# A change to a kernel

A Trainium2 kernel in Tile for eight cores. Each change is traced through the code before it is run; then its result is given, and at the end why.

## The inputs

From the reference program:

~~~python
D_MODEL = 2048
BATCH = 1
SEQ = 512
DEPTH = 1
W_CONV = D_MODEL // 2
CONV_GROUPS = 8
W_MLSTM = D_MODEL - W_CONV
N_HEADS_M = 4
HEAD_DIM_M = W_MLSTM // N_HEADS_M
CONV_WIDTH = 3
CHUNK = 64
D_FF = 5632
LN_EPS = 1e-5
HEAD_NORM_EPS = 1e-6
N_IN = 3 * W_CONV + 4 * W_MLSTM + 2 * N_HEADS_M
kernel_name = "hybrid_shortconv_mlstm_convffn_deepnorm"
_drawn_inputs = setup_float32
def setup_float32(seed: int = 0) -> dict:
    key = jax.random.key(0)
    ks = jax.random.split(key, 16)
    beta = (8 * DEPTH) ** -0.25
    nrm = jax.random.normal
    x = nrm(ks[0], (BATCH, SEQ, D_MODEL), jnp.float32)
    col_scale = jnp.ones((N_IN,), jnp.float32)
    col_scale = col_scale.at[2 * W_CONV:3 * W_CONV].set(beta)
    col_scale = col_scale.at[3 * W_CONV + 2 * W_MLSTM:3 * W_CONV + 3 * W_MLSTM].set(beta)
    w_in = nrm(ks[1], (DEPTH, D_MODEL, N_IN), jnp.float32) * (D_MODEL ** -0.5) * col_scale
    b_i = 0.1 * nrm(ks[2], (DEPTH, N_HEADS_M), jnp.float32)
    b_f = jnp.linspace(3.0, 6.0, N_HEADS_M, dtype=jnp.float32) + 0.1 * nrm(ks[3], (DEPTH, N_HEADS_M), jnp.float32)
    b_gates = jnp.concatenate([b_i, b_f], axis=-1)
    w_sc_conv = nrm(ks[4], (DEPTH, CONV_WIDTH, W_CONV), jnp.float32) * (CONV_WIDTH ** -0.5)
    mh_gain = 1.0 + 0.02 * nrm(ks[5], (DEPTH, W_MLSTM), jnp.float32)
    w_out = nrm(ks[6], (DEPTH, D_MODEL, D_MODEL), jnp.float32) * (D_MODEL ** -0.5) * beta
    ln1_g = 1.0 + 0.02 * nrm(ks[7], (DEPTH, D_MODEL), jnp.float32)
    ln1_b = 0.02 * nrm(ks[8], (DEPTH, D_MODEL), jnp.float32)
    w_up = nrm(ks[9], (DEPTH, D_MODEL, 2 * D_FF), jnp.float32) * (D_MODEL ** -0.5)
    w_ffn_conv = nrm(ks[10], (DEPTH, CONV_WIDTH, 2 * D_FF), jnp.float32) * (CONV_WIDTH ** -0.5)
    b_ffn_conv = 0.02 * nrm(ks[11], (DEPTH, 2 * D_FF), jnp.float32)
    w_down = nrm(ks[12], (DEPTH, D_FF, D_MODEL), jnp.float32) * (D_FF ** -0.5) * beta
    ln2_g = 1.0 + 0.02 * nrm(ks[13], (DEPTH, D_MODEL), jnp.float32)
    ln2_b = 0.02 * nrm(ks[14], (DEPTH, D_MODEL), jnp.float32)
    return {"x": x, "w_in": w_in, "b_gates": b_gates, "w_sc_conv": w_sc_conv,
            "mh_gain": mh_gain, "w_out": w_out, "ln1_g": ln1_g, "ln1_b": ln1_b,
            "w_up": w_up, "w_ffn_conv": w_ffn_conv, "b_ffn_conv": b_ffn_conv,
            "w_down": w_down, "ln2_g": ln2_g, "ln2_b": ln2_b}
def setup_float32(seed=0):
    import zlib
    import numpy as np
    out = dict(_drawn_inputs(seed))
    spreads = {}
    factors = {'mh_gain': 21.367,
     'ln1_g': 2.709,
     'ln1_b': 2.721,
     'b_ffn_conv': 6.774,
     'ln2_g': 7.7,
     'ln2_b': 7.74}
    for name, (base, spread) in spreads.items():
        noise = np.random.default_rng([zlib.crc32(name.encode()), seed]).standard_normal(out[name].shape)
        drawn = base * np.exp(spread * noise) if base else spread * noise
        out[name] = __import__('jax').numpy.asarray(drawn.astype(out[name].dtype))
    for name, factor in factors.items():
        out[name] = (out[name] * factor).astype(out[name].dtype)
    return out
def setup_inputs():
    return {k: jnp.asarray(v).astype(jnp.bfloat16) for k, v in setup_float32(0).items()}
~~~

## The kernel

This version passes the check below.

~~~python
from concourse import bass, mybir
from concourse.libnrt import (
    PhysicalAddress,
    TRN2_NUM_CORES_PER_NODE,
    get_dma_mask_from_physical,
    logical_to_physical_core_id,
)
S = 512
D = 2048
FF = 5632
ALPHA = 2.0 ** 0.25
LN_EPS = 1e-5
HN_EPS = 1e-6
GROUPS = [list(range(8))]
NODE = TRN2_NUM_CORES_PER_NODE
def input_shard_spec():
    c = ("core_a", "core_b", "hbm")
    return {
        "w_out": (None, None, c),
        "w_down": (None, None, c),
        "w_sc_conv": (None, None, c),
        "mh_gain": (None, c),
        "ln2_g": (None, c),
        "ln2_b": (None, c),
    }
def _partners(node_id_4):
    phys = [logical_to_physical_core_id(lg, node_id_4, trn_type="TRN2") for lg in range(NODE)]
    out = {}
    for lg, p in enumerate(phys):
        q = phys[lg ^ 1]
        out[p] = (q, get_dma_mask_from_physical(p, q))
    return out
def kernel(tc, ins, outs):
    nc = tc.nc
    bf = mybir.dt.bfloat16
    f32 = mybir.dt.float32
    A = mybir.ActivationFunctionType
    M = mybir.AluOpType
    E = mybir.EngineType
    ds = bass.ds
    pid = nc.partition_id()
    x, w_in, w_up, w_dn, w_out = ins["x"], ins["w_in"], ins["w_up"], ins["w_down"], ins["w_out"]
    same = _partners(0) == _partners(1)
    ctxs = []
    def enter(c):
        v = c.__enter__()
        ctxs.append(c)
        return v
    P = enter(tc.sbuf_pool(name="per", bufs=1))
    PS = enter(tc.psum_pool(name="ps", bufs=6))
    PT = enter(tc.psum_pool(name="pt", bufs=2))
    def mm_tile():
        return PS.tile([128, 512], f32, name="mm", tag="mm")
    CA = 256
    wua = P.tile([128, 2, 8, 2, CA], bf, name="wua")
    wub = P.tile([128, 2, 8, 2, 704 - CA], bf, name="wub")
    wuh = P.tile([128, 2, 8, 2, 64], bf, name="wuh")
    zg = [P.tile([128, 8, S], bf, name=f"zg{j}") for j in range(2)]
    prm = P.tile([128, 128], bf, name="prm")
    pf = P.tile([128, 80], f32, name="pf")
    gb = P.tile([128, 16, 2], bf, name="gb")
    own = P.tile([128, 2, 2], f32, name="own")
    idb = P.tile([128, 128], bf, name="idb")
    idf = P.tile([128, 128], f32, name="idf")
    onesf = P.tile([128, 128], f32, name="onesf")
    triu = P.tile([128, 128], f32, name="triu")
    mhalf = P.tile([128, 4], f32, name="mhalf")
    l2g = P.tile([128, 256], bf, name="l2g")
    l2b = P.tile([128, 256], bf, name="l2b")
    zb = P.tile([128, 2, S], bf, name="zb")
    x1a = P.tile([128, 2, S], bf, name="x1a")
    rbc = P.tile([128, S], f32, name="rbc")
    nbc = P.tile([128, S], f32, name="nbc")
    GB = P.tile([128, 11, 2], f32, name="GB")
    stg = P.tile([128, 8, 8], f32, name="stg")
    junk = P.tile([1, 4], f32, name="junk")
    early_cm = tc.sbuf_pool(name="early", bufs=1)
    EP = early_cm.__enter__()
    w1_cm = tc.sbuf_pool(name="wk1", bufs=2)
    W = w1_cm.__enter__()
    xT = EP.tile([128, 16, S], bf, name="xT")
    wo = EP.tile([128, 16, 256], bf, name="wo")
    ycv = EP.tile([128, 8, S], bf, name="ycv")
    yml = EP.tile([128, 8, S], bf, name="yml")
    mqk = EP.tile([128, 2, S], bf, name="mqk")
    pqk = EP.tile([128, 2, S], bf, name="pqk")
    vall = EP.tile([128, 2, 4, 128], bf, name="vall")
    onesb = EP.tile([128, 1], bf, name="onesb")
    win = EP.tile([128, 16, 7, 128], bf, name="win")
    wg = EP.tile([128, 16, 8], bf, name="wg")
    warm = EP.tile([128, S], bf, name="warm")
    head = pid // 2
    enter(tc.manual_schedule())
    nc.vector.memset(warm[:], 0.0)
    wir = w_in[0, :, 0:7168].rearrange("(k p) (j c) -> p k j c", p=128, j=7)
    def load_win(k0, kn, j):
        nc.sync.dma_start(out=win[:, k0:k0 + kn, j, :], in_=wir[:, k0:k0 + kn, j, ds(pid * 128, 128)])
    nc.gpsimd.memset(prm[:], 0.0)
    for c in range(4):
        for k in range(4 * c, 4 * c + 4):
            e = nc.sync if k % 4 == 1 else nc.scalar
            e.dma_start_transpose(out=xT[:, k, :], in_=x[0, :, k * 128:(k + 1) * 128])
        for j in (3, 4, 5):
            load_win(4 * c, 4, j)
        if c == 0:
            nc.sync.dma_start(out=wg[:], in_=w_in[0, :, 7168:7176].rearrange("(k p) c -> p k c", p=128))
    nc.vector.memset(onesf[:], 1.0)
    nc.vector.memset(mhalf[:], -0.5)
    nc.vector.memset(onesb[:], 1.0)
    nc.vector.memset(junk[:], 0.0)
    nc.scalar.activation(junk[:, 0:1], junk[:, 0:1], A.Softplus)
    q = nc.gpsimd
    nc.gpsimd.affine_select(out=idf[:], in_=onesf[:], pattern=[[1, 128]], compare_op=M.is_equal,
                            fill=0.0, base=0, channel_multiplier=-1)
    nc.gpsimd.affine_select(out=triu[:], in_=onesf[:], pattern=[[1, 128]], compare_op=M.is_ge,
                            fill=0.0, base=0, channel_multiplier=-1)
    bgt = P.tile([128, 8], bf, name="bgt")
    bg = P.tile([128, 2], f32, name="bg")
    q.dma_start(out=bgt[:], in_=ins["b_gates"][0:1, :].broadcast_to([128, 8]))
    wfc, bfc = ins["w_ffn_conv"], ins["b_ffn_conv"]
    q.dma_start(out=prm[44:47, :], in_=ins["w_sc_conv"][0])
    q.dma_start(out=prm[47:48, :], in_=ins["mh_gain"][0:1, :])
    q.dma_start(out=prm[48:64, :], in_=ins["ln1_g"][0].rearrange("(j c) -> j c", c=128))
    q.dma_start(out=prm[64:80, :], in_=ins["ln1_b"][0].rearrange("(j c) -> j c", c=128))
    for h, base in ((0, 0), (1, FF)):
        for t in range(3):
            q.dma_start(out=prm[h * 15 + t * 5:h * 15 + t * 5 + 5, :],
                        in_=wfc[0, t, ds(pid * 704 + base, 640)].rearrange("(j c) -> j c", c=128))
        q.dma_start(out=prm[30:33, h * 64:h * 64 + 64], in_=wfc[0, :, ds(pid * 704 + base + 640, 64)])
        q.dma_start(out=prm[33 + 5 * h:38 + 5 * h, :],
                    in_=bfc[0, ds(pid * 704 + base, 640)].rearrange("(j c) -> j c", c=128))
        q.dma_start(out=prm[43:44, h * 64:h * 64 + 64], in_=bfc[0:1, ds(pid * 704 + base + 640, 64)])
    q.dma_start(out=l2g[:], in_=ins["ln2_g"][0:1, :].broadcast_to([128, 256]))
    q.dma_start(out=l2b[:], in_=ins["ln2_b"][0:1, :].broadcast_to([128, 256]))
    nc.vector.tensor_copy(idb[:], idf[:])
    wt = PS.tile([128, S], f32, name="mm", tag="mm")
    for _ in range(6):
        nc.tensor.matmul(wt[:], lhsT=warm[:, 0:128], rhs=warm[:], start=True, stop=True)
    for j in (1, 2, 0, 6):
        for c in range(2):
            load_win(8 * c, 8, j)
    wor = w_out[0].rearrange("(k p) c -> p k c", p=128)
    for k in range(0, 16, 4):
        nc.sync.dma_start(out=wo[:, k:k + 4, :], in_=wor[:, k:k + 4, :])
    wur = w_up[0].rearrange("(r j p) f -> p j r f", j=2, p=128)
    def load_up(t, c0, cn, j, st_):
        for r in range(0, 8, st_):
            for h, base in ((0, 0), (1, FF)):
                nc.sync.dma_start(out=t[:, j, r:r + st_, h, :],
                                  in_=wur[:, j, r:r + st_, ds(pid * 704 + base + c0, cn)])
    load_up(wua, 0, CA, 0, 2)
    load_up(wua, 0, CA, 1, 2)
    load_up(wub, CA, 704 - CA, 0, 1)
    cc_cm = tc.collective(replica_groups=GROUPS,
                          shared_outs=[ycv[:], yml[:], zg[0][:], zg[1][:], pqk[:], vall[:], stg[:]], sems=7)
    qp, kp, vp = mm_tile(), mm_tile(), mm_tile()
    gp = PT.tile([128, 4, 8], f32, name="tp", tag="tp")
    nc.tensor.matmul(gp[:].rearrange("p b c -> p (b c)"), lhsT=warm[:, 0:128], rhs=warm[:, 0:32], start=True, stop=False)
    for k in range(16):
        for t, j in ((qp, 3), (kp, 4), (vp, 5)):
            nc.tensor.matmul(t[:], lhsT=win[:, k, j, :], rhs=xT[:, k, :], start=(k == 0), stop=(k == 15))
        for b in range(4):
            nc.tensor.matmul(gp[:, b, :], lhsT=xT[:, k, b * 128:(b + 1) * 128], rhs=wg[:, k, :],
                             start=False, stop=(k == 15 and b == 3))
    vT = W.tile([128, S], bf, name="vT", bufs=1)
    gs = W.tile([128, 4, 8], f32, name="gs", bufs=1)
    nc.scalar.mul(mqk[:, 0, :], qp[:], 1.0 / 16.0)
    nc.vector.tensor_copy(vT[:], vp[:])
    nc.vector.tensor_copy(bg[:, 0:1], bgt[:, ds(head, 1)])
    nc.vector.tensor_scalar(bg[:, 1:2], bgt[:, ds(head + 4, 1)], -1.0, None, op0=M.mult)
    nc.vector.tensor_copy(gs[:], gp[:])
    nc.scalar.copy(mqk[:, 1, :], kp[:])
    def proj(j, mids={}):
        t = mm_tile()
        for k in range(16):
            if k in mids:
                mids[k]()
            nc.tensor.matmul(t[:], lhsT=win[:, k, j, :], rhs=xT[:, k, :], start=(k == 0), stop=(k == 15))
        return t
    xdone = W.tile([128, 16], bf, name="xdone", bufs=1)
    nc.gpsimd.tensor_copy(xdone[:], xT[:, :, 0])
    cc = cc_cm.__enter__()
    sems = cc.sems
    npeer = bin(_partners(0)[0][1]).count("1")
    def pair_send(dst_ap, src_ap, sem):
        for arm in tc.SwitchCoreId([E.Pool], n=NODE if same else 4 * NODE):
            dst, mask = _partners(arm.node_id_4 & 1)[arm.pa.phys]
            pa = PhysicalAddress.from_phys(dst)
            cc.remote_dma(dst_ap, src_ap, remote_sem=sem, pid=pa.pnc, routing_id=pa.rid, dma_engine_mask=mask)
        cc.wait_inc(sem, npeer, acquire=[dst_ap])
    pair_send(pqk[:], mqk[:], sems[0])
    sp_ = W.tile([128, 4], f32, name="sp_", bufs=1)
    pre = W.tile([128, 4], f32, name="pre", bufs=1)
    acol = W.tile([128, 4], f32, name="acol", bufs=1)
    nF = W.tile([128, 4], f32, name="nF", bufs=1)
    dga = W.tile([128, 4, 128], f32, name="dga", bufs=1)
    Mb = W.tile([128, S], f32, name="Mb", bufs=1)
    nc.scalar.activation(sp_[:], gs[:, :, ds(head + 4, 1)].rearrange("p b o -> p (b o)"), A.Softplus, scale=-1.0, bias=bg[:, 1:2])
    nc.scalar.activation(junk[:, 0:1], junk[:, 0:1], A.Exp)
    nc.vector.memset(pre[:, 0:1], 0.0)
    nc.vector.tensor_tensor_scan(pre[:, 1:4], sp_[:, 0:3], sp_[:, 0:3], 0.0, op0=M.add, op1=M.bypass)
    vtp = PT.tile([128, S], bf, name="tp", tag="tp")
    Fp = PT.tile([128, 4], f32, name="tp", tag="tp")
    def mid_v():
        for b in range(4):
            nc.tensor.transpose(vtp[:, b * 128:(b + 1) * 128], vT[:, b * 128:(b + 1) * 128], idb[:])
    def mid_F():
        nc.tensor.matmul(Fp[:], lhsT=triu[:], rhs=sp_[:], start=True, stop=False)
        nc.tensor.matmul(Fp[:], lhsT=onesf[:], rhs=pre[:], start=False, stop=True)
        nc.vector.scalar_tensor_tensor(acol[:], gs[:, :, ds(head, 1)].rearrange("p b o -> p (b o)"), bg[:, 0:1], Fp[:],
                                       op0=M.add, op1=M.add)
        for b in range(4):
            nc.vector.tensor_scalar(dga[:, b, :], idf[:], acol[:, b:b + 1], None, op0=M.mult)
        nc.vector.tensor_copy(nF[:], Fp[:])
        nc.vector.tensor_copy(vall[:, 0], vtp[:].rearrange("p (b e) -> p b e", b=4))
    abp = mm_tile()
    def mid_ab():
        for b in range(4):
            nc.tensor.matmul(abp[:, b * 128:(b + 1) * 128], lhsT=onesf[:], rhs=dga[:, b, :], start=True, stop=True)
        nc.vector.tensor_tensor_scan(Mb[:], abp[:], dga[:].rearrange("p b c -> p (b c)"), 0.0, op0=M.max, op1=M.bypass)
    ccp = proj(1, {4: mid_v, 6: mid_F, 13: mid_ab})
    pair_send(vall[:, 1], vall[:, 0], sems[6])
    cc_sb = W.tile([128, S], bf, name="ccsb", bufs=1)
    nc.scalar.copy(cc_sb[:], ccp[:])
    Dms = []
    for b in range(4):
        n = S - 128 * b
        Dm = W.tile([128, n], f32, name=f"Dm{b}", bufs=1)
        nc.scalar.activation(Dm[:, 0:n], Mb[:, b * 128:S], A.Exp, bias=acol[:, b:b + 1], scale=-1.0)
        nc.gpsimd.affine_select(out=Dm[:, 0:128], in_=Dm[:, 0:128], pattern=[[1, 128]], compare_op=M.is_ge,
                                fill=0.0, base=0, channel_multiplier=-1)
        Dms.append(Dm)
    mx = W.tile([128, 4, 128], f32, name="mx", tag="fa", bufs=3)
    emn = W.tile([128, 4], f32, name="emn", bufs=1)
    nc.gpsimd.tensor_tensor(mx[:], Mb[:].rearrange("p (b c) -> p b c", b=4), idf[:].unsqueeze(1).to_broadcast([128, 4, 128]), op=M.mult)
    ptp = PT.tile([128, 80], bf, name="tp", tag="tp")
    def mid_p():
        nc.tensor.transpose(ptp[:], prm[0:80, :], idb[0:80, 0:80])
        nc.scalar.copy(pf[:], ptp[:])
    chp = proj(2, {8: mid_p})
    nc.gpsimd.tensor_copy(gb[:].rearrange("p k two -> p two k"), pf[:, 48:80].rearrange("p (two k) -> p two k", two=2))
    nc.gpsimd.tensor_copy(own[:, 0, :], pf[:, ds(48 + 2 * pid, 2)])
    nc.gpsimd.tensor_copy(own[:, 1, :], pf[:, ds(64 + 2 * pid, 2)])
    ch = W.tile([128, S + 2], bf, name="ch", bufs=1)
    nc.gpsimd.memset(ch[:, 0:2], 0.0)
    sps = [mm_tile(), mm_tile(), mm_tile()]
    spo = [sps[0][:, 0:512], sps[1][:, 0:384], sps[2][:, 0:256], sps[2][:, 256:384]]
    for b in range(4):
        nc.tensor.matmul(spo[b], lhsT=mqk[:, 1, b * 128:(b + 1) * 128], rhs=mqk[:, 0, b * 128:S], start=True, stop=False)
        nc.tensor.matmul(spo[b], lhsT=pqk[:, 1, b * 128:(b + 1) * 128], rhs=pqk[:, 0, b * 128:S], start=False, stop=True)
    nc.vector.tensor_tensor(ch[:, 2:S + 2], chp[:], cc_sb[:], op=M.mult)
    t0 = W.tile([128, S], f32, name="t0", tag="fa", bufs=3)
    t1 = W.tile([128, S], f32, name="t1", tag="fa", bufs=3)
    nc.scalar.activation(t0[:], ch[:, 2:S + 2], A.Copy, scale=pf[:, 46:47])
    ST = []
    for b in range(4):
        n = S - 128 * b
        st = W.tile([128, n], bf, name=f"st{b}", bufs=1)
        nc.vector.tensor_tensor(st[:, 0:n], spo[b], Dms[b][:, 0:n], op=M.mult)
        ST.append(st)
    nc.vector.scalar_tensor_tensor(t1[:], ch[:, 1:S + 1], pf[:, 45:46], t0[:], op0=M.mult, op1=M.add)
    nc.vector.scalar_tensor_tensor(t0[:], ch[:, 0:S], pf[:, 44:45], t1[:], op0=M.mult, op1=M.add)
    xo = W.tile([128, 2, S], bf, name="xo", bufs=1)
    nc.gpsimd.tensor_copy(xo[:], xT[:, ds(pid * 2, 2), :])
    xg = W.tile([128, 2, S], f32, name="xg", bufs=1)
    for j in range(2):
        nc.gpsimd.tensor_scalar(xg[:, j, :], xo[:, j, :], own[:, 0, j:j + 1], ALPHA, op0=M.mult, op1=M.mult)
    mc = W.tile([128, 4], f32, name="mc", bufs=1)
    nc.vector.tensor_reduce(mc[:], mx[:], axis=mybir.AxisListType.X, op=M.add)
    nc.vector.tensor_tensor(mc[:], nF[:], mc[:], op=M.subtract)
    nc.scalar.activation(emn[:], mc[:], A.Exp)
    hg2 = W.tile([128, 1], f32, name="hg2", bufs=1)
    nc.vector.tensor_scalar(hg2[:], pf[:, 47:48], 0.5, None, op0=M.mult)
    hn = W.tile([128, 4, 128], bf, name="hn", bufs=1)
    dnp = PT.tile([128, 4], f32, name="tp", tag="tp")
    nps = [mm_tile(), mm_tile()]
    mv = W.tile([128, 4, 2], f32, name="mv", bufs=1)
    def mid_num():
        for b in range(4):
            npz = nps[b // 2][:, (b % 2) * 256:(b % 2) * 256 + 256]
            for s in range(b + 1):
                nc.tensor.matmul(npz.rearrange("p (h e) -> p h e", h=2), lhsT=ST[s][:, (b - s) * 128:(b - s + 1) * 128],
                                 rhs=vall[:, :, s, :], start=(s == 0), stop=(s == b))
            for s in range(b + 1):
                nc.tensor.matmul(dnp[:, b:b + 1], lhsT=ST[s][:, (b - s) * 128:(b - s + 1) * 128], rhs=onesb[:],
                                 start=(s == 0), stop=(s == b))
    cbp = proj(0, {6: mid_num})
    for b in range(4):
        bs = W.tile([128, 6], f32, name="bs")
        nc.vector.bn_stats(bs[:], nps[b // 2][:, (b % 2) * 256:(b % 2) * 256 + 256])
        nc.vector.bn_aggr(mv[:, b, :], bs[:])
    dn_ = W.tile([128, 4, 4], f32, name="dn", bufs=1)
    nc.vector.scalar_tensor_tensor(dn_[:, 1], dnp[:], -1.0, emn[:], op0=M.mult, op1=M.max)
    nc.vector.tensor_tensor(dn_[:, 0], dnp[:], dn_[:, 1], op=M.max)
    nc.vector.reciprocal(dn_[:, 1], dn_[:, 0])
    nc.vector.tensor_tensor(dn_[:, 2], mv[:, :, 1], dn_[:, 1], op=M.mult)
    nc.vector.tensor_tensor(dn_[:, 2], dn_[:, 2], dn_[:, 1], op=M.mult)
    nc.vector.tensor_scalar(dn_[:, 2], dn_[:, 2], HN_EPS, None, op0=M.add)
    nc.gpsimd.tensor_tensor(dn_[:, 3], dn_[:, 2], mhalf[:], op=M.pow)
    ymine = W.tile([128, S], bf, name="ymine", bufs=1)
    nc.vector.tensor_tensor(ymine[:], cbp[:], t0[:], op=M.mult)
    cc.remote_dma_broadcast_einops(ycv[:], ymine[:], remote_sem=sems[1], repeat="R p f -> S p R f")
    cc.wait_inc(sems[1], 16, acquire=[ycv[:]])
    nc.vector.tensor_tensor(dn_[:, 3], dn_[:, 3], dn_[:, 1], op=M.mult)
    for b in range(4):
        nc.vector.tensor_scalar(hn[:, b, :], nps[b // 2][:, (b % 2) * 256:(b % 2) * 256 + 128], mv[:, b, 0:1],
                                dn_[:, 3, b:b + 1], op0=M.subtract, op1=M.mult)
    htp = PT.tile([128, S], bf, name="tp", tag="tp")
    def mid_h():
        for b in range(4):
            nc.tensor.transpose(htp[:, b * 128:(b + 1) * 128], hn[:, b, :], idb[:])
    op_ = proj(6, {14: mid_h})
    th = W.tile([128, S], f32, name="th", tag="fa", bufs=3)
    nc.scalar.activation(th[:], op_[:], A.Tanh, scale=0.5)
    nc.scalar.activation(junk[:, 1:2], junk[:, 1:2], A.Silu)
    hgs = W.tile([128, S], f32, name="hgs", tag="fa", bufs=3)
    nc.vector.tensor_scalar(hgs[:], htp[:], hg2[:], None, op0=M.mult)
    ymm = W.tile([128, S], bf, name="ymm", bufs=1)
    nc.vector.scalar_tensor_tensor(ymm[:], th[:], 1.0, hgs[:], op0=M.add, op1=M.mult)
    cc.remote_dma_broadcast_einops(yml[:], ymm[:], remote_sem=sems[2], repeat="R p f -> S p R f")
    cc.wait_inc(sems[2], 16, acquire=[yml[:]])
    zp = [mm_tile(), mm_tile()]
    def zmm(j, half, src):
        for r in range(8):
            nc.tensor.matmul(zp[j][:], lhsT=wo[:, 8 * half + r, j * 128:(j + 1) * 128], rhs=src[:, r, :],
                             start=(half == 0 and r == 0), stop=(half == 1 and r == 7))
    def w_mm(out, i, j, r, rhs, start, stop):
        if i < 10:
            c = (i // 2) * 128
            w = wua[:, j, r, i % 2, c:c + 128] if c < CA else wub[:, j, r, i % 2, c - CA:c - CA + 128]
            nc.tensor.matmul(out, lhsT=w, rhs=rhs, start=start, stop=stop)
        else:
            nc.tensor.matmul(out, lhsT=wuh[:, j, r].rearrange("p h c -> p (h c)"), rhs=rhs, start=start, stop=stop)
    gbp = PS.tile([128, 11, 2], f32, name="mm", tag="mm")
    gbw = mm_tile()
    def gb_mm(i, js=(0, 1)):
        for j in js:
            for r in range(8):
                w_mm(gbp[:, i, :], i, j, r, gb[:, 2 * r + j, :], j == 0 and r == 0, j == 1 and r == 7)
    gb_mm(0)
    gb_mm(1)
    zmm(0, 0, ycv)
    zmm(1, 0, ycv)
    gb_mm(2)
    gb_mm(3)
    stp = PT.tile([128, 4, 2], f32, name="tp", tag="tp")
    zs = [W.tile([128, S], bf, name=f"zs{j}", bufs=1) for j in range(2)]
    sq = [W.tile([128, S], bf, name=f"sq{j}", bufs=1) for j in range(2)]
    for j in range(2):
        zmm(j, 1, yml)
        nc.vector.scalar_tensor_tensor(zs[j][:], zp[j][:], own[:, 0, j:j + 1], xg[:, j, :], op0=M.mult, op1=M.add)
        cc.remote_dma_broadcast_einops(zg[j][:], zs[j][:], remote_sem=sems[3 + j], repeat="R p f -> S p R f")
        cc.wait_inc(sems[3 + j], 16, acquire=[zg[j][:]])
        nc.vector.scalar_tensor_tensor(zb[:, j, :], xo[:, j, :], ALPHA, zp[j][:], op0=M.mult, op1=M.add)
        nc.scalar.activation(sq[j][:], zb[:, j, :], A.Square)
    nc.vector.memset(wub[:, 1, 0, :, 0:1], 0.0)
    load_up(wub, CA, 704 - CA, 1, 1)
    for _ in range(4):
        nc.tensor.matmul(gbw[:], lhsT=wo[:, 0, 0:128], rhs=ycv[:, 0, :], start=True, stop=True)
    for b in range(4):
        for o in range(2):
            for j in range(2):
                src = sq[j][:] if o else zb[:, j, :]
                nc.tensor.matmul(stp[:, b, o:o + 1], lhsT=src[:, b * 128:(b + 1) * 128], rhs=onesb[:],
                                 start=(j == 0), stop=(j == 1))
    sts = W.tile([128, 8], f32, name="sts", bufs=1)
    nc.vector.tensor_copy(sts[:], stp[:].rearrange("p b o -> p (b o)"))
    cc.remote_dma_broadcast_einops(stg[:], sts[:], remote_sem=sems[5], repeat="R p f -> S p R f")
    cc.wait_inc(sems[5], 16, acquire=[stg[:]])
    cc_cm.__exit__(None, None, None)
    w1_cm.__exit__(None, None, None)
    early_cm.__exit__(None, None, None)
    L_cm = tc.sbuf_pool(name="late", bufs=1)
    L = L_cm.__enter__()
    w2_cm = tc.sbuf_pool(name="wk2", bufs=2)
    W = w2_cm.__enter__()
    hg = [L.tile([128, 8, S], bf, name=f"hg{i}") for i in range(5)]
    wd = L.tile([128, 8, 5, 256], bf, name="wd")
    wdh = L.tile([128, 4, 256], bf, name="wdh")
    hh = L.tile([128, 8, S], bf, name="hh")
    st2g = L.tile([128, 4, 8, 6], f32, name="st2g")
    yog = [L.tile([128, 8, 256], bf, name=f"yog{b}") for b in range(4)]
    cc_cm = tc.collective(replica_groups=GROUPS,
                          shared_outs=[t[:] for t in hg] + [hh[0:64], st2g[:]] + [t[:] for t in yog], sems=14)
    wdr = w_dn[0].rearrange("(r f) c -> f r c", r=8)
    for h in range(2):
        nc.sync.dma_start(out=wdh[64 * h:64 * h + 64], in_=wdr[640:704].rearrange("f (r h) c -> f h r c", h=2)[:, h])
    for j in range(5):
        for r in range(0, 8, 4):
            nc.sync.dma_start(out=wd[:, r:r + 4, j, :], in_=wdr[j * 128:(j + 1) * 128, r:r + 4])
    ups = {}
    gq = [(gi, j, r) for gi in (10, 5, 4, 7, 6, 9, 8) for j in range(2) for r in range(8)]
    def up_mm(i, js=(0, 1), ng=0):
        for j in js:
            for r in range(8):
                w_mm(ups[i][:], i, j, r, zg[j][:, r, :], j == 0 and r == 0, j == 1 and r == 7)
                for _ in range(ng):
                    if gq:
                        gi, gj, gr = gq.pop(0)
                        w_mm(gbp[:, gi, :], gi, gj, gr, gb[:, 2 * gr + gj, :], gj == 0 and gr == 0, gj == 1 and gr == 7)
    for i in (1, 0, 3, 2):
        ups[i] = mm_tile()
        up_mm(i, (0,))
    nc.scalar.copy(GB[:, 0:4, :], gbp[:, 0:4, :])
    tot = W.tile([128, 4, 2], f32, name="tot", bufs=1)
    nc.vector.tensor_reduce(tot[:].rearrange("p b o -> p (b o)"), stg[:].rearrange("p r c -> p c r"),
                            axis=mybir.AxisListType.X, op=M.add)
    mu = W.tile([128, 4], f32, name="mu", bufs=1)
    v1 = W.tile([128, 4], f32, name="v1", bufs=1)
    v2 = W.tile([128, 4], f32, name="v2", bufs=1)
    rs = W.tile([128, 4, 2], f32, name="rs", bufs=1)
    nc.vector.tensor_scalar(mu[:], tot[:, :, 0], 1.0 / D, None, op0=M.mult)
    nc.vector.tensor_tensor(v1[:], mu[:], mu[:], op=M.mult)
    nc.vector.scalar_tensor_tensor(v2[:], tot[:, :, 1], 1.0 / D, v1[:], op0=M.mult, op1=M.subtract)
    nc.vector.tensor_scalar(v2[:], v2[:], 0.0, LN_EPS, op0=M.max, op1=M.add)
    nc.gpsimd.tensor_tensor(rs[:, :, 0], v2[:], mhalf[:], op=M.pow)
    nc.vector.scalar_tensor_tensor(rs[:, :, 1], mu[:], -1.0, rs[:, :, 0], op0=M.mult, op1=M.mult)
    dgs = {}
    for o in range(2):
        for b in range(4):
            dg = W.tile([128, 128], f32, name="dg", bufs=8)
            nc.vector.tensor_scalar(dg[:], idf[:], rs[:, b, o:o + 1], None, op0=M.mult)
            dgs[b, o] = dg
    up_mm(1, (1,))
    for o, t in ((0, rbc), (1, nbc)):
        bp = PT.tile([128, S], f32, name="tp", tag="tp")
        for b in range(4):
            nc.tensor.matmul(bp[:, b * 128:(b + 1) * 128], lhsT=onesf[:], rhs=dgs[b, o][:], start=True, stop=True)
        nc.scalar.copy(t[:], bp[:])
    cc = cc_cm.__enter__()
    sems = cc.sems
    ub = [L.tile([128, S + 2], bf, name=f"u{i}") for i in range(3)]
    for u in ub:
        nc.gpsimd.memset(u[:, 0:2], 0.0)
    accs = {}
    nbs = {}
    us = {}
    cnt = [0]
    def tap(i):
        return [pf[:, t * 5 + i // 2 + 15 * (i % 2):][:, 0:1] if i < 10 else pf[:, 30 + t:31 + t] for t in range(3)]
    def nbias(i):
        nb = W.tile([128, S], bf, name="nb")
        nc.gpsimd.tensor_scalar(nb[:], nbc[:], GB[:, i, 0:1], GB[:, i, 1:2], op0=M.mult, op1=M.add)
        nbs[i] = nb
    def s1(i):
        tt = W.tile([128, S], bf, name="tt")
        nc.vector.tensor_tensor(tt[:], ups[i][:], rbc[:], op=M.mult)
        u = ub[cnt[0] % 3]
        cnt[0] += 1
        nc.vector.tensor_tensor(u[:, 2:S + 2], tt[:], nbs[i][:], op=M.add)
        bc = pf[:, 33 + 5 * (i % 2) + i // 2:][:, 0:1] if i < 10 else pf[:, 43:44]
        a0 = W.tile([128, S], bf, name="a0")
        nc.scalar.activation(a0[:], u[:, 2:S + 2], A.Identity, scale=tap(i)[2], bias=bc)
        b1 = W.tile([128, S], bf, name="b1")
        nc.scalar.activation(b1[:], u[:, 1:S + 1], A.Copy, scale=tap(i)[1])
        us[i] = (u, a0, b1)
    def s3(i):
        u, a0, b1 = us[i]
        a1 = W.tile([128, S], bf, name="a1")
        nc.vector.tensor_tensor(a1[:], b1[:], a0[:], op=M.add)
        a2 = W.tile([128, S], bf, name="a2", bufs=4)
        nc.vector.scalar_tensor_tensor(a2[:], u[:, 0:S], tap(i)[0], a1[:], op0=M.mult, op1=M.add)
        accs[i] = a2
    sgs = {}
    def g1(i):
        sg = W.tile([128, S], bf, name="sg")
        if i == 10:
            nc.scalar.activation(sg[0:64, :], accs[10][64:128, :], A.Silu)
        else:
            nc.scalar.activation(sg[:], accs[i][:], A.Silu)
        sgs[i] = sg
    def g2(i):
        h = W.tile([128, S], bf, name="h")
        if i == 10:
            nc.vector.tensor_tensor(h[0:64, :], sgs[i][0:64, :], accs[10][0:64, :], op=M.mult)
            cc.remote_dma_broadcast_einops(hh[0:64], h[0:64, :], remote_sem=sems[5], repeat="R p f -> S p R f")
            cc.wait_inc(sems[5], 16, acquire=[hh[0:64]])
            hv = hh[:].rearrange("p (r h) f -> p h r f", h=2)
            nc.sync.dma_start(out=hv[64:128, 0], in_=hv[0:64, 1])
        else:
            jt = i // 2
            nc.vector.tensor_tensor(h[:], sgs[i][:], accs[i - 1][:], op=M.mult)
            cc.remote_dma_broadcast_einops(hg[jt][:], h[:], remote_sem=sems[jt], repeat="R p f -> S p R f")
            cc.wait_inc(sems[jt], 16, acquire=[hg[jt][:]])
    def resid(j):
        xt = W.tile([128, S], f32, name="xt", bufs=1)
        nc.vector.tensor_tensor(xt[:], zb[:, j, :], rbc[:], op=M.mult)
        nc.vector.tensor_tensor(xt[:], xt[:], nbc[:], op=M.add)
        nc.vector.tensor_scalar(xt[:], xt[:], own[:, 0, j:j + 1], own[:, 1, j:j + 1], op0=M.mult, op1=M.add)
        nc.vector.tensor_scalar(x1a[:, j, :], xt[:], ALPHA, None, op0=M.mult)
    for j in range(2):
        nc.vector.tensor_copy(wuh[:, j], wub[:, j, :, :, 640 - CA:704 - CA])
    seq = (1, 0, 3, 2, 10, 5, 4, 7, 6, 9, 8)
    nbias(1)
    for n_, i in enumerate(seq):
        nxt = seq[n_ + 1] if n_ + 1 < len(seq) else None
        if 0 < n_ < 4:
            up_mm(i, (1,), 5)
            if n_ == 3:
                nc.scalar.copy(GB[:, 4:11, :], gbp[:, 4:11, :])
        elif n_ >= 4:
            ups[i] = mm_tile()
            up_mm(i)
        s1(i)
        if nxt is not None:
            nbias(nxt)
        s3(i)
        if i % 2 or i == 10:
            g1(i)
        if i % 2 == 0:
            g2(i if i == 10 else i + 1)
        if i in (7, 6):
            resid(7 - i)
    dps = [mm_tile() for _ in range(4)]
    def dn_res(b):
        for j in range(2):
            nc.tensor.matmul(dps[b][:, j * 128:(j + 1) * 128], lhsT=x1a[:, j, b * 128:(b + 1) * 128], rhs=idb[:],
                             start=False, stop=False)
    def dn(b, jt, last=False):
        for r in range(8):
            if jt == 5:
                if r % 2 == 0:
                    nc.tensor.matmul(dps[b][:, 0:256], lhsT=hh[:, r, b * 128:(b + 1) * 128], rhs=wdh[:, r // 2, :],
                                     start=False, stop=False)
            else:
                nc.tensor.matmul(dps[b][:, 0:256], lhsT=hg[jt][:, r, b * 128:(b + 1) * 128], rhs=wd[:, r, jt, :],
                                 start=(jt == 0 and r == 0), stop=(last and r == 7))
    def fin_a(b):
        bs = W.tile([128, 6], f32, name="bs2")
        nc.vector.bn_stats(bs[:], dps[b][:, 0:256])
        cc.remote_dma_broadcast_einops(st2g[:, b], bs[:], remote_sem=sems[6 + b], repeat="R p f -> S p R f")
        cc.wait_inc(sems[6 + b], 16, acquire=[st2g[:, b]])
    def fin_b(b):
        mv = W.tile([128, 2], f32, name="mv2")
        nc.vector.bn_aggr(mv[:], st2g[:, b].rearrange("p r c -> p (r c)"))
        v = W.tile([128, 1], f32, name="v3")
        nc.vector.tensor_scalar(v[:], mv[:, 1:2], LN_EPS, None, op0=M.add)
        nc.gpsimd.tensor_tensor(v[:], v[:], mhalf[:, 0:1], op=M.pow)
        y = W.tile([128, 256], f32, name="yo1")
        nc.vector.scalar_tensor_tensor(y[:], dps[b][:, 0:256], mv[:, 0:1], l2g[:], op0=M.subtract, op1=M.mult)
        yo = W.tile([128, 256], bf, name="yo")
        nc.vector.scalar_tensor_tensor(yo[:], y[:], v[:], l2b[:], op0=M.mult, op1=M.add)
        cc.remote_dma_broadcast_einops(yog[b][:], yo[:], remote_sem=sems[10 + b], repeat="R p f -> S p R f")
        cc.wait_inc(sems[10 + b], 16, acquire=[yog[b][:]])
        for r in range(0, 8, 4):
            nc.sync.dma_start(out=outs[0][0, b * 128:(b + 1) * 128, r * 256:(r + 4) * 256].rearrange("p (r c) -> p r c", r=4),
                              in_=yog[b][:, r:r + 4])
    for b in (0, 1):
        dn(b, 0)
        dn_res(b)
        for jt in (5, 1, 2, 3):
            dn(b, jt)
    dn(0, 4, True)
    fin_a(0)
    dn(1, 4, True)
    fin_a(1)
    fin_b(0)
    fin_b(1)
    for b in (2, 3):
        dn(b, 0)
        dn_res(b)
        for jt in (5, 1, 2, 3):
            dn(b, jt)
        dn(b, 4, True)
        fin_a(b)
        fin_b(b)
    cc_cm.__exit__(None, None, None)
    w2_cm.__exit__(None, None, None)
    L_cm.__exit__(None, None, None)
    for c in reversed(ctxs):
        c.__exit__(None, None, None)
~~~

## The check

Each version is built for the chip and then run in the instruction-level simulator with its race detector on. The run must end, and the outputs must be finite and agree with the reference within bounds. A version can fail by a data race, a semaphore race, a deadlock, NaN or inf, wrong values, a read of memory that it has not written, or a refusal by the build. The simulator fills memory that was never written with NaN and refuses most reads of bytes that still belong to an earlier tile. Tile gives a tile its slot at its first write; tiles of one tag take their slots in the order in which the code first writes them, while other ready work may be reordered; a deadlock over slots is found when the kernel is built.

## Change 1, to the kernel above

~~~diff
--- before.py
+++ after.py
@@ -93,17 +93,16 @@
     enter(tc.manual_schedule())
     nc.vector.memset(warm[:], 0.0)
     wir = w_in[0, :, 0:7168].rearrange("(k p) (j c) -> p k j c", p=128, j=7)
-    def load_win(k0, kn, j):
-        nc.sync.dma_start(out=win[:, k0:k0 + kn, j, :], in_=wir[:, k0:k0 + kn, j, ds(pid * 128, 128)])
+    def load_win(k0, kn, j, e=nc.sync):
+        e.dma_start(out=win[:, k0:k0 + kn, j, :], in_=wir[:, k0:k0 + kn, j, ds(pid * 128, 128)])
     nc.gpsimd.memset(prm[:], 0.0)
     for c in range(4):
         for k in range(4 * c, 4 * c + 4):
-            e = nc.sync if k % 4 == 1 else nc.scalar
-            e.dma_start_transpose(out=xT[:, k, :], in_=x[0, :, k * 128:(k + 1) * 128])
-        for j in (3, 4, 5):
-            load_win(4 * c, 4, j)
+            nc.sync.dma_start_transpose(out=xT[:, k, :], in_=x[0, :, k * 128:(k + 1) * 128])
+        for j in (3, 4, 5, 1):
+            load_win(4 * c, 4, j, nc.scalar)
         if c == 0:
-            nc.sync.dma_start(out=wg[:], in_=w_in[0, :, 7168:7176].rearrange("(k p) c -> p k c", p=128))
+            nc.scalar.dma_start(out=wg[:], in_=w_in[0, :, 7168:7176].rearrange("(k p) c -> p k c", p=128))
     nc.vector.memset(onesf[:], 1.0)
     nc.vector.memset(mhalf[:], -0.5)
     nc.vector.memset(onesb[:], 1.0)
@@ -136,7 +135,7 @@
     wt = PS.tile([128, S], f32, name="mm", tag="mm")
     for _ in range(6):
         nc.tensor.matmul(wt[:], lhsT=warm[:, 0:128], rhs=warm[:], start=True, stop=True)
-    for j in (1, 2, 0, 6):
+    for j in (2, 0, 6):
         for c in range(2):
             load_win(8 * c, 8, j)
     wor = w_out[0].rearrange("(k p) c -> p k c", p=128)
@@ -153,11 +152,11 @@
     load_up(wub, CA, 704 - CA, 0, 1)
     cc_cm = tc.collective(replica_groups=GROUPS,
                           shared_outs=[ycv[:], yml[:], zg[0][:], zg[1][:], pqk[:], vall[:], stg[:]], sems=7)
-    qp, kp, vp = mm_tile(), mm_tile(), mm_tile()
+    qp, kp, vp, ccp = mm_tile(), mm_tile(), mm_tile(), mm_tile()
     gp = PT.tile([128, 4, 8], f32, name="tp", tag="tp")
     nc.tensor.matmul(gp[:].rearrange("p b c -> p (b c)"), lhsT=warm[:, 0:128], rhs=warm[:, 0:32], start=True, stop=False)
     for k in range(16):
-        for t, j in ((qp, 3), (kp, 4), (vp, 5)):
+        for t, j in ((qp, 3), (kp, 4), (vp, 5), (ccp, 1)):
             nc.tensor.matmul(t[:], lhsT=win[:, k, j, :], rhs=xT[:, k, :], start=(k == 0), stop=(k == 15))
         for b in range(4):
             nc.tensor.matmul(gp[:, b, :], lhsT=xT[:, k, b * 128:(b + 1) * 128], rhs=wg[:, k, :],
@@ -218,10 +217,14 @@
         for b in range(4):
             nc.tensor.matmul(abp[:, b * 128:(b + 1) * 128], lhsT=onesf[:], rhs=dga[:, b, :], start=True, stop=True)
         nc.vector.tensor_tensor_scan(Mb[:], abp[:], dga[:].rearrange("p b c -> p (b c)"), 0.0, op0=M.max, op1=M.bypass)
-    ccp = proj(1, {4: mid_v, 6: mid_F, 13: mid_ab})
-    pair_send(vall[:, 1], vall[:, 0], sems[6])
+    ptp = PT.tile([128, 80], bf, name="tp", tag="tp")
+    def mid_p():
+        nc.tensor.transpose(ptp[:], prm[0:80, :], idb[0:80, 0:80])
+        nc.scalar.copy(pf[:], ptp[:])
     cc_sb = W.tile([128, S], bf, name="ccsb", bufs=1)
     nc.scalar.copy(cc_sb[:], ccp[:])
+    chp = proj(2, {4: mid_v, 6: mid_F, 12: mid_p, 13: mid_ab})
+    pair_send(vall[:, 1], vall[:, 0], sems[6])
     Dms = []
     for b in range(4):
         n = S - 128 * b
@@ -233,11 +236,6 @@
     mx = W.tile([128, 4, 128], f32, name="mx", tag="fa", bufs=3)
     emn = W.tile([128, 4], f32, name="emn", bufs=1)
     nc.gpsimd.tensor_tensor(mx[:], Mb[:].rearrange("p (b c) -> p b c", b=4), idf[:].unsqueeze(1).to_broadcast([128, 4, 128]), op=M.mult)
-    ptp = PT.tile([128, 80], bf, name="tp", tag="tp")
-    def mid_p():
-        nc.tensor.transpose(ptp[:], prm[0:80, :], idb[0:80, 0:80])
-        nc.scalar.copy(pf[:], ptp[:])
-    chp = proj(2, {8: mid_p})
     nc.gpsimd.tensor_copy(gb[:].rearrange("p k two -> p two k"), pf[:, 48:80].rearrange("p (two k) -> p two k", two=2))
     nc.gpsimd.tensor_copy(own[:, 0, :], pf[:, ds(48 + 2 * pid, 2)])
     nc.gpsimd.tensor_copy(own[:, 1, :], pf[:, ds(64 + 2 * pid, 2)])
@@ -245,10 +243,12 @@
     nc.gpsimd.memset(ch[:, 0:2], 0.0)
     sps = [mm_tile(), mm_tile(), mm_tile()]
     spo = [sps[0][:, 0:512], sps[1][:, 0:384], sps[2][:, 0:256], sps[2][:, 256:384]]
-    for b in range(4):
+    def mid_sc():
+      for b in range(4):
         nc.tensor.matmul(spo[b], lhsT=mqk[:, 1, b * 128:(b + 1) * 128], rhs=mqk[:, 0, b * 128:S], start=True, stop=False)
         nc.tensor.matmul(spo[b], lhsT=pqk[:, 1, b * 128:(b + 1) * 128], rhs=pqk[:, 0, b * 128:S], start=False, stop=True)
     nc.vector.tensor_tensor(ch[:, 2:S + 2], chp[:], cc_sb[:], op=M.mult)
+    cbp = proj(0, {12: mid_sc})
     t0 = W.tile([128, S], f32, name="t0", tag="fa", bufs=3)
     t1 = W.tile([128, S], f32, name="t1", tag="fa", bufs=3)
     nc.scalar.activation(t0[:], ch[:, 2:S + 2], A.Copy, scale=pf[:, 46:47])
@@ -265,6 +265,10 @@
     xg = W.tile([128, 2, S], f32, name="xg", bufs=1)
     for j in range(2):
         nc.gpsimd.tensor_scalar(xg[:, j, :], xo[:, j, :], own[:, 0, j:j + 1], ALPHA, op0=M.mult, op1=M.mult)
+    ymine = W.tile([128, S], bf, name="ymine", bufs=1)
+    nc.vector.tensor_tensor(ymine[:], cbp[:], t0[:], op=M.mult)
+    cc.remote_dma_broadcast_einops(ycv[:], ymine[:], remote_sem=sems[1], repeat="R p f -> S p R f")
+    cc.wait_inc(sems[1], 16, acquire=[ycv[:]])
     mc = W.tile([128, 4], f32, name="mc", bufs=1)
     nc.vector.tensor_reduce(mc[:], mx[:], axis=mybir.AxisListType.X, op=M.add)
     nc.vector.tensor_tensor(mc[:], nF[:], mc[:], op=M.subtract)
@@ -284,7 +288,7 @@
             for s in range(b + 1):
                 nc.tensor.matmul(dnp[:, b:b + 1], lhsT=ST[s][:, (b - s) * 128:(b - s + 1) * 128], rhs=onesb[:],
                                  start=(s == 0), stop=(s == b))
-    cbp = proj(0, {6: mid_num})
+    op_ = proj(6, {8: mid_num})
     for b in range(4):
         bs = W.tile([128, 6], f32, name="bs")
         nc.vector.bn_stats(bs[:], nps[b // 2][:, (b % 2) * 256:(b % 2) * 256 + 256])
@@ -297,10 +301,6 @@
     nc.vector.tensor_tensor(dn_[:, 2], dn_[:, 2], dn_[:, 1], op=M.mult)
     nc.vector.tensor_scalar(dn_[:, 2], dn_[:, 2], HN_EPS, None, op0=M.add)
     nc.gpsimd.tensor_tensor(dn_[:, 3], dn_[:, 2], mhalf[:], op=M.pow)
-    ymine = W.tile([128, S], bf, name="ymine", bufs=1)
-    nc.vector.tensor_tensor(ymine[:], cbp[:], t0[:], op=M.mult)
-    cc.remote_dma_broadcast_einops(ycv[:], ymine[:], remote_sem=sems[1], repeat="R p f -> S p R f")
-    cc.wait_inc(sems[1], 16, acquire=[ycv[:]])
     nc.vector.tensor_tensor(dn_[:, 3], dn_[:, 3], dn_[:, 1], op=M.mult)
     for b in range(4):
         nc.vector.tensor_scalar(hn[:, b, :], nps[b // 2][:, (b % 2) * 256:(b % 2) * 256 + 128], mv[:, b, 0:1],
@@ -309,16 +309,9 @@
     def mid_h():
         for b in range(4):
             nc.tensor.transpose(htp[:, b * 128:(b + 1) * 128], hn[:, b, :], idb[:])
-    op_ = proj(6, {14: mid_h})
     th = W.tile([128, S], f32, name="th", tag="fa", bufs=3)
     nc.scalar.activation(th[:], op_[:], A.Tanh, scale=0.5)
     nc.scalar.activation(junk[:, 1:2], junk[:, 1:2], A.Silu)
-    hgs = W.tile([128, S], f32, name="hgs", tag="fa", bufs=3)
-    nc.vector.tensor_scalar(hgs[:], htp[:], hg2[:], None, op0=M.mult)
-    ymm = W.tile([128, S], bf, name="ymm", bufs=1)
-    nc.vector.scalar_tensor_tensor(ymm[:], th[:], 1.0, hgs[:], op0=M.add, op1=M.mult)
-    cc.remote_dma_broadcast_einops(yml[:], ymm[:], remote_sem=sems[2], repeat="R p f -> S p R f")
-    cc.wait_inc(sems[2], 16, acquire=[yml[:]])
     zp = [mm_tile(), mm_tile()]
     def zmm(j, half, src):
         for r in range(8):
@@ -338,9 +331,16 @@
             for r in range(8):
                 w_mm(gbp[:, i, :], i, j, r, gb[:, 2 * r + j, :], j == 0 and r == 0, j == 1 and r == 7)
     gb_mm(0)
+    zmm(0, 0, ycv)
+    mid_h()
+    hgs = W.tile([128, S], f32, name="hgs", tag="fa", bufs=3)
+    nc.vector.tensor_scalar(hgs[:], htp[:], hg2[:], None, op0=M.mult)
+    ymm = W.tile([128, S], bf, name="ymm", bufs=1)
+    nc.vector.scalar_tensor_tensor(ymm[:], th[:], 1.0, hgs[:], op0=M.add, op1=M.mult)
+    cc.remote_dma_broadcast_einops(yml[:], ymm[:], remote_sem=sems[2], repeat="R p f -> S p R f")
+    cc.wait_inc(sems[2], 16, acquire=[yml[:]])
+    zmm(1, 0, ycv)
     gb_mm(1)
-    zmm(0, 0, ycv)
-    zmm(1, 0, ycv)
     gb_mm(2)
     gb_mm(3)
     stp = PT.tile([128, 4, 2], f32, name="tp", tag="tp")
@@ -482,18 +482,26 @@
             nc.vector.tensor_tensor(h[:], sgs[i][:], accs[i - 1][:], op=M.mult)
             cc.remote_dma_broadcast_einops(hg[jt][:], h[:], remote_sem=sems[jt], repeat="R p f -> S p R f")
             cc.wait_inc(sems[jt], 16, acquire=[hg[jt][:]])
-    def resid(j):
-        xt = W.tile([128, S], f32, name="xt", bufs=1)
-        nc.vector.tensor_tensor(xt[:], zb[:, j, :], rbc[:], op=M.mult)
-        nc.vector.tensor_tensor(xt[:], xt[:], nbc[:], op=M.add)
-        nc.vector.tensor_scalar(xt[:], xt[:], own[:, 0, j:j + 1], own[:, 1, j:j + 1], op0=M.mult, op1=M.add)
-        nc.vector.tensor_scalar(x1a[:, j, :], xt[:], ALPHA, None, op0=M.mult)
+    xt = [W.tile([128, S], f32, name=f"xt{j}", bufs=1) for j in range(2)]
+    rq = []
+    for j in range(2):
+        rq += [lambda j=j: nc.gpsimd.tensor_tensor(xt[j][:], zb[:, j, :], rbc[:], op=M.mult),
+               lambda j=j: nc.gpsimd.tensor_tensor(xt[j][:], xt[j][:], nbc[:], op=M.add),
+               lambda j=j: nc.gpsimd.tensor_scalar(xt[j][:], xt[j][:], own[:, 0, j:j + 1], own[:, 1, j:j + 1], op0=M.mult, op1=M.add),
+               lambda j=j: nc.gpsimd.tensor_scalar(x1a[:, j, :], xt[j][:], ALPHA, None, op0=M.mult)]
     for j in range(2):
         nc.vector.tensor_copy(wuh[:, j], wub[:, j, :, :, 640 - CA:704 - CA])
     seq = (1, 0, 3, 2, 10, 5, 4, 7, 6, 9, 8)
     nbias(1)
+    nbias(0)
+    def tail_(i):
+        s3(i)
+        if i % 2 or i == 10:
+            g1(i)
+        elif i % 2 == 0:
+            g2(i + 1)
     for n_, i in enumerate(seq):
-        nxt = seq[n_ + 1] if n_ + 1 < len(seq) else None
+        prev = seq[n_ - 1] if n_ else None
         if 0 < n_ < 4:
             up_mm(i, (1,), 5)
             if n_ == 3:
@@ -502,15 +510,18 @@
             ups[i] = mm_tile()
             up_mm(i)
         s1(i)
-        if nxt is not None:
-            nbias(nxt)
-        s3(i)
-        if i % 2 or i == 10:
-            g1(i)
-        if i % 2 == 0:
-            g2(i if i == 10 else i + 1)
-        if i in (7, 6):
-            resid(7 - i)
+        if n_ + 2 < len(seq):
+            nbias(seq[n_ + 2])
+        if prev is not None and prev != 9:
+            tail_(prev)
+        if prev == 5:
+            g2(10)
+        for _ in range(2):
+            if n_ >= 3 and rq:
+                rq.pop(0)()
+        if i == 9:
+            tail_(9)
+    tail_(8)
     dps = [mm_tile() for _ in range(4)]
     def dn_res(b):
         for j in range(2):
~~~

### Trace

**Step 1. The hunks.**
- Loads: all sixteen `xT` transposes go to `nc.sync`; `win` for j = 3, 4, 5, 1 and `wg` go to `nc.scalar`.
- The late load loop drops j = 1.
- `ccp` becomes a fourth tile of the first loop (tag `mm`).
- `proj(1, …)` goes; `proj(2)` carries `mid_v`, `mid_F`, `mid_p`, `mid_ab`; `ptp` (tag `tp`) moves up.
- Score matmuls become `mid_sc` inside `proj(0)`; the `ymine` send on `sems[1]` moves up.
- `mid_num` moves into `proj(6)`; `mid_h` and the `ymm` send move behind `zmm(0, 0, ycv)`.
- `resid` becomes eight GpSimd lambdas in `rq`, with two `xt` tiles.
- The FFN loop is skewed: `nbias` runs two tiles ahead, `tail_(prev)` one behind, and `g2(10)` is late.

**Step 2. Loads.** Is every `win` column present? j = 3, 4, 5, 1 arrive in four chunks of 4, and j = 2, 0, 6 in two chunks of 8, so all seven are written before their matmuls. `ds(pid * 128, 128)` now sits on the Activation queue; that engine already takes `ds(head + 4, 1)`, which derives from `pid`. The Trainium skill's DMA page warns that transposes issued from two streams corrupt each other; here only SP issues transposes, which leaves one stream. `xdone` still reads `xT[:, :, 0]`, all sixteen k, before `cc_cm.__enter__()`.

**Step 3. PSUM tag `mm`, six slots, in order of first write.**
- wt, qp, kp, vp, ccp, chp fill slots 1 to 6.
- abp (k = 13 of `proj(2)`) takes wt's slot, which has only matmuls as accessors.
- cbp takes qp's, freed by `nc.scalar.mul(mqk[:, 0, :]…)`.
- sps 0, 1, 2 take those of kp, vp, ccp, freed by `mqk[:, 1, :]`, `vT` and `cc_sb`, all emitted earlier.
- op_ takes abp's, freed by the `Mb` scan.
- nps0 takes chp's (the `ch` product); nps1 takes that of sps 0, freed by `ST`.

Could `ymine` wait on something behind `mid_num` on the PE? It needs cbp and `t0`; Vector reaches it after the `ST` products, which need `mid_sc` and `Dms`. All of these precede `mid_num`. Then gbp and zp0 take the other two sps slots, freed by `ST`, zp1 takes cbp's, freed by `ymine`, and gbw takes op_'s, freed by `th`. No cycle appears.

**Step 4. PSUM tag `tp`, two slots.** gp A, vtp B, Fp A (after the `gs` copy), ptp A (after `nF` in `mid_F`, k = 6, before k = 12), dnp and htp the slots freed by the `vall[:, 0]` copy and the `pf` copy, stp the one that dnp frees. Each releasing reader is emitted before the next writer.

**Step 5. Exchanges.** Does the moved `ymine` send create a circle between cores? If its wait holds Pool, what is owed by Pool to a peer's `ymine`? The `Dm` selects and `ch` memset, both earlier on Pool. The later `pow` into `dn_[:, 3]` feeds only `hn`. `mid_h` sits behind `zmm(0, 0, ycv)`, which needs all `ycv`; no `ymine` needs `ymm`. The semaphores keep one use each: 0, 6, 1, 2, 3, 4, 5. The `fa` tag sees mx, t0, t1, th (after the last read of t1), hgs (after `ymine`), so it turns over too.

**Step 6. `mid_p` and `mid_sc`.** `pf` is written by `nc.scalar.copy(pf[:], ptp[:])` at k = 12 of `proj(2)`; `gb`, `own` and `t0` read it later. The two-space `for` inside `mid_sc` is valid Python. `nps` groups run one after another in a bank, so each finished group keeps its data when the next start clears the bits, as the Trainium skill's PSUM page describes.

**Step 7. Skewed loop, buffer turnover.** Sequence: 1, 0, 3, 2, 10, 5, 4, 7, 6, 9, 8.
- `a0`, `b1` (2 slots): `s1(0)` takes the second slot, then `tail_(1)` frees the first, and `s1(3)` follows. At n_ = 9, `tail_(6)` and `tail_(9)` both run; `s1(8)` then finds free slots.
- `sg` (2 slots): `sg` of 10 and of 5 coexist; `g2(10)` comes right after `tail_(5)`, before `sg` of 7.
- `a2` (4 slots): at most a few live, for example 10, 5, 4.
- `g2` pairs: prev = 0 gives 1, 2 gives 3, 4 gives 5, 6 gives 7, the final `tail_(8)` gives 9; 10 is explicit. Each is sent once.

So the build should find no cycle over slots here.

**Step 8. `rq`.** Pops of two run at n_ = 3, 4, 5, 6, eight lambdas in all, before `dn_res` reads `x1a`. The operands `zb`, `rbc`, `nbc`, `own` are SBUF tiles, which GpSimd may touch. `j=j` binds each index. The added `xt` tile costs 2 KiB per partition.

**Step 9. `nbias` two ahead: who writes `GB` first?** `nbias(i)` reads `GB[:, i, 0:1]` and `GB[:, i, 1:2]` as scalars. `GB` has two writers:
- `nc.scalar.copy(GB[:, 0:4, :], gbp[:, 0:4, :])`, before the loop;
- `nc.scalar.copy(GB[:, 4:11, :], gbp[:, 4:11, :])`, inside `if n_ == 3:`.

By hand:
- before the loop: `nbias(1)` and `nbias(0)`, columns 1 and 0, written;
- n_ = 0: `nbias(seq[2])` = 3, written;
- n_ = 1: `nbias(seq[3])` = 2, written;
- n_ = 2: `nbias(seq[4])` = 10. Column 10 belongs to 4:11, whose copy is traced only on the next trip, n_ = 3.

In the old loop `nbias(10)` came at n_ = 3, after that copy. Could a dependency rescue the read? The read comes first in program order, so the later copy is ordered after it as a write after read, not before it. Could `gbp[:, 10]` matter? The read goes to `GB`, not `gbp`. Does anything else fill `GB`? There is no memset, and `GB` sits in pool `per` with one buffer for the whole kernel, so its bytes 80 to 87 per partition are untouched.

**Step 10. Consequence.** The GpSimd `tensor_scalar` for tile 10 takes two scalars from never-written SBUF, which the simulator fills with NaN. Unstopped, `nbs[10]` would be NaN, then `u`, `accs[10]`, `hh`, and every output through `dn(b, 5)`. The remaining reads are sound: n_ = 3 reads column 5 after the copy, and later trips follow it.

**Step 11. Weighing.** Steps 2 to 8 closed. Step 9 stands on every schedule: column 10 of `GB` is read one trip before its only writer. The first symptom should be the read of unwritten memory at that GpSimd instruction; a report as NaN would be the same fault seen one step later. The forecast is a failure by a read of memory never written.

Verdict before the run: it reads memory that it has not written, or goes out of bounds (chance of passing: 3 in 100).

### Result

The version read memory that it had not written, or went out of bounds.

~~~text
concourse.bass_interp.WorkerFailure: Worker process crashed during simulation: 1 (exit code 1), 2 (exit code 1), 3 (exit code 1), 4 (exit code 1), 5 (exit code 1), 6 (exit code 1), 7 (exit code 1), 8 (exit code 1)
Worker 1 raised RuntimeError: Attempt to read data for sbuf tensor GB_130 (id: 26) accessed memory that's uninitialized
(The other workers' errors are in this exception's `raised`, and on stderr.)
~~~

## Trying a fix

Step 9 found this fault: the uninitialized `GB_130` of the message, raised by Worker 1, is `GB`, whose column 10 `nbias(seq[4])` reads at `n_` = 2. The repair must fill that column before the read. Its sums in `gbp` are already complete, so an earlier copy of column 10 keeps the two-tile lead.

~~~diff
--- before.py
+++ after.py
@@ -505,6 +505,8 @@
         if 0 < n_ < 4:
             up_mm(i, (1,), 5)
+            if n_ == 2:
+                nc.scalar.copy(GB[:, 10:11, :], gbp[:, 10:11, :])
             if n_ == 3:
-                nc.scalar.copy(GB[:, 4:11, :], gbp[:, 4:11, :])
+                nc.scalar.copy(GB[:, 4:10, :], gbp[:, 4:10, :])
         elif n_ >= 4:
             ups[i] = mm_tile()
~~~

The first two `up_mm(i, (1,), 5)` calls issue 40 entries of `gq` each, so 80 are done by the copy at `n_` = 2: exactly tiles 10, 5, 4, 7, 6, with no group open. Columns 4 to 9 follow at `n_` = 3, before `nbias(5)`. The new PSUM read only makes later `gbp` matmuls wait. Slots and space stay as they were, about 200 KB per partition. What remains is a race or another fault of the simulated run that the crash hid. Chance of passing: 86 in 100.

The patched version passed the check.

The run confirms that column 10 was the missing write and the check finds no second fault behind it; the patched version was not run on a chip. The patch cures the fault and keeps the two-tile lead, at the price of one more ScalarE copy. "only makes later `gbp` matmuls wait" is too narrow: PE matmuls queued behind them, and ScalarE work queued behind the copy, can wait too.

## Why change 1 failed

A read like this one, of SBUF bytes that only this core's own instructions fill, needs a write of the same bytes ahead of it in program order. Where the write is traced later, tracked dependencies hold it back behind the read and do not bring it forward. That uninitialized bytes may not be read comes from the message; the order comes from the code.

The kernel before the change called `nbias(nxt)` one tile ahead, so tile 10 came behind the copy of the same trip.

A chip would be harmed too (not run): the bias of tile 10 would come from whatever bytes lay in `GB`, and flow into `hh` and the output.

The trace in hindsight. The forecast was right. Step 9 decided it, by running `nbias` trip by trip.

One step is false. Step 7 says of `a2` "at most a few live, for example 10, 5, 4". `g2(10)`, the last reader of tile 10's accumulator, is traced at n_ = 6, and `s3(4)` first writes its own at n_ = 7. At most two are live in code order, such as 10 and 5, so four slots still suffice. Step 5's list of Pool work is incomplete: the `pair_send` of `mqk`, which a peer's `mid_sc` reads as `pqk`, is also issued from Pool. It too is traced earlier, and `cc.wait_inc` by default holds no engine, so the step's conclusion stands.

The result settles step 11's doubt about the symptom: the read itself was stopped, before any NaN report. The build did finish, which agrees with the slot counts of steps 3, 4 and 7, and the patched version passed with those slots unchanged.

To carry over. When a software-pipelined loop fetches further ahead, list the trip at which each index is now read and compare it with the trip whose conditional copy writes that index; a writer inside the loop does not move with the reader.
